# A change to a kernel

A Trainium2 kernel in raw Bass. Each change is traced through the code before it is run; then its result is given, and at the end why.

## The inputs

From the reference program:

~~~python
D_MODEL = 1024
BATCH = 1
SEQ = 1024
DEPTH = 2
DEC_BATCH = 1
DEC_SEQ = 32
PAST_LEN = 512
CHUNK = 64
N_A = DEPTH // 2
N_B = DEPTH - N_A
GLA_HEADS = 4
GLA_DK = D_MODEL // 2 // GLA_HEADS
GLA_DV = D_MODEL // GLA_HEADS
GLA_GATE_RANK = 16
GLA_TAU = 16.0
MLA_HEADS = 8
NOPE_DIM = 128
ROPE_DIM = 64
V_DIM = 128
Q_RANK = 512
KV_RANK = 256
ROPE_THETA = 10000.0
Q_BLOCK = 128
D_FF = 2816
CONV_W = 3
EPS = 1e-6
kernel_name = "yoco_gla_mla_convglu_stream_step"
_drawn_inputs = setup_inputs
def setup_inputs(seed: int = 0) -> dict:
    key = jax.random.key(seed)
    ks = iter(jax.random.split(key, 40))
    def nrm(shape, scale=1.0):
        return scale * jax.random.normal(next(ks), shape, jnp.float32)
    def gain(shape):
        return 1.0 + nrm(shape, 0.02)
    dk, dv = GLA_HEADS * GLA_DK, GLA_HEADS * GLA_DV
    return {
        "x_prompt": nrm((BATCH, SEQ, D_MODEL)),
        "x_sample": nrm((DEC_BATCH, DEC_SEQ, D_MODEL)),
        "state_gla": nrm((N_A, DEC_BATCH, GLA_HEADS, GLA_DK, GLA_DV)),
        "state_ffn_conv": nrm((DEPTH, DEC_BATCH, CONV_W - 1, D_FF)),
        "cache_mla_ckv": nrm((DEC_BATCH, PAST_LEN, KV_RANK)),
        "cache_mla_kpe": nrm((DEC_BATCH, PAST_LEN, ROPE_DIM)),
        "norm_mix": gain((DEPTH, D_MODEL)),
        "norm_ffn": gain((DEPTH, D_MODEL)),
        "w_ffn_in": nrm((DEPTH, D_MODEL, 2 * D_FF), D_MODEL ** -0.5),
        "ffn_conv_w": nrm((DEPTH, CONV_W, D_FF), CONV_W ** -0.5),
        "ffn_conv_b": nrm((DEPTH, D_FF), 0.02),
        "w_ffn_out": nrm((DEPTH, D_FF, D_MODEL), 0.5 * D_FF ** -0.5),
        "w_gla_in": nrm((N_A, D_MODEL, 2 * dk + 2 * dv), D_MODEL ** -0.5),
        "w_gla_a1": nrm((N_A, D_MODEL, GLA_GATE_RANK), D_MODEL ** -0.5),
        "w_gla_a2": nrm((N_A, GLA_GATE_RANK, dk), GLA_GATE_RANK ** -0.5),
        "b_gla_a": nrm((N_A, dk), 0.1),
        "gla_out_norm": gain((N_A, GLA_DV)),
        "w_gla_out": nrm((N_A, dv, D_MODEL), 0.5 * dv ** -0.5),
        "w_mla_dq": nrm((N_B, D_MODEL, Q_RANK), D_MODEL ** -0.5),
        "mla_q_norm": gain((N_B, Q_RANK)),
        "w_mla_uq": nrm((N_B, Q_RANK, MLA_HEADS * (NOPE_DIM + ROPE_DIM)), Q_RANK ** -0.5),
        "mla_qn_norm": gain((N_B, NOPE_DIM)),
        "mla_qp_norm": gain((N_B, ROPE_DIM)),
        "w_mla_out": nrm((N_B, MLA_HEADS * V_DIM, D_MODEL), 0.5 * (MLA_HEADS * V_DIM) ** -0.5),
        "kv_stream_norm": gain((D_MODEL,)),
        "w_mla_dkv": nrm((D_MODEL, KV_RANK + ROPE_DIM), D_MODEL ** -0.5),
        "mla_kv_norm": gain((KV_RANK,)),
        "w_mla_ukv": nrm((KV_RANK, MLA_HEADS * (NOPE_DIM + V_DIM)), KV_RANK ** -0.5),
        "mla_kn_norm": gain((NOPE_DIM,)),
        "mla_kp_norm": gain((ROPE_DIM,)),
    }
def setup_inputs(seed=0):
    import zlib
    import numpy as np
    out = dict(_drawn_inputs(seed))
    spreads = {}
    factors = {'cache_mla_kpe': 3.42,
     'ffn_conv_b': 6.778,
     'gla_out_norm': 8.0,
     'mla_q_norm': 8.0,
     'mla_qn_norm': 8.0,
     'mla_qp_norm': 30.233,
     'kv_stream_norm': 2.774,
     'mla_kv_norm': 3.056,
     'mla_kn_norm': 8.0,
     'mla_kp_norm': 9.134}
    for name, (base, spread) in spreads.items():
        noise = np.random.default_rng([zlib.crc32(name.encode()), seed]).standard_normal(out[name].shape)
        drawn = base * np.exp(spread * noise) if base else spread * noise
        out[name] = __import__('jax').numpy.asarray(drawn.astype(out[name].dtype))
    for name, factor in factors.items():
        out[name] = (out[name] * factor).astype(out[name].dtype)
    return out
~~~

## The kernel

This version passes the check below. Parts that the changes do not touch are left out, as marked.

~~~python
from contextlib import ExitStack
import numpy as np
import concourse.bass as bass
from concourse import mybir
F32 = mybir.dt.float32
F32R = mybir.dt.float32r
U32 = mybir.dt.uint32
ALU = mybir.AluOpType
ACT = mybir.ActivationFunctionType
AX = mybir.AxisListType
P = 128
D = 1024
KD = D // P
SEQ, DEC, PAST = 1024, 32, 512
T = SEQ + DEC
TC = T // 3
NCH = T // TC
EPS = 1e-6
GH, DK, DV, GRANK = 4, 128, 256, 16
GRP = 128
NG = SEQ // GRP
LEVELS = (64, 32, 16, 8, 4, 2, 1)
TAU = 16.0
MH, NOPE, ROPE, QR, KVR = 8, 128, 64, 512, 256
# ... lines 25 to 28 left out
SCALE = float(NOPE + ROPE) ** -0.5
MASKED = -1e30
FF = 2816
NF = FF // P
NFG = NF // 2
# ... lines 34 to 40 stand in the diff
HK = KD // 2
QB = HK * P
WC = 2048
TOK = [(t * P, P) for t in range(NG)] + [(SEQ, DEC)]
# ... lines 45 to 48 left out
def constants():
# ... lines 50 to 52 left out
    for m in range(P):
        half, first, r = ROPE // 2, m // ROPE * ROPE, m % ROPE
# ... lines 55 to 62 left out
    half = ROPE // 2
# ... lines 64 to 67 left out
def build(nc, A, O):
    ctx = ExitStack()
    with ctx:
        base = (nc.sbuf_base + 31) // 32 * 32
        def at(name, shape, col, dt=F32):
# ... lines 73 to 137 left out
        T_AT = {"T3": (R, R + HB), "T4": (R + 7 * HB, R + 2 * HB),
                "T1": (R + 6 * HB, R + 3 * HB), "T2": (R + 5 * HB, R + 4 * HB)}
        t_hi = {n: at(f"{n}hi", [P, HK, TH], a, F32R) for n, (a, _) in T_AT.items()}
# ... lines 141 to 147 left out
        GA_AT = [T_AT[n] for n in ("T2", "T2", "T1")]
        fahi = [at(f"fahi{i}", [P, 2, T], GA_AT[i][0], F32R) for i in range(NG2)]
        falo = [at(f"falo{i}", [P, 2, T], GA_AT[i][1], F32R) for i in range(NG2)]
        fa32 = [at(f"fa32{i}", [P, 2, T], GA_AT[i][1]) for i in range(NG2)]
# ... lines 152 to 228 left out
        def nth(name, n):
            return SECOND[name][1] + n
        def S(name):
            name = SECOND[name][0] if name in SECOND else name
            if name not in sems:
                sems[name] = ctx.enter_context(nc.semaphore(name))
            return sems[name]
        def apart(dve):
            dve.memset(scrap[:, :], 0.0)
        def chunk(c0, it=None, pairs=0):
            dyn = 0 if it is None else it * (2 * pairs)
            half = 0 if it is None else it * pairs
            return c0 % 2, c0 + dyn, c0 // 2 + 1 + half, c0
        def act_split(act, c, cols, bufs=None):
            slot, n, loads, _ = c
            hi, raw, _ = bufs or (whi[slot], wraw[slot], wlo[slot])
            act.wait_ge(S(f"w_loaded{slot}"), 32 * loads)
            act.activation(hi[:, 0:cols], raw[:, 0:cols], ACT.Copy).then_inc(S("w_hi"), 1)
        def pool_split(pool, c, cols, bufs=None):
            slot, n, loads, _ = c
            hi, raw, lo = bufs or (whi[slot], wraw[slot], wlo[slot])
            pool.wait_ge(S("w_hi"), n + 1)
            pool.tensor_tensor(lo[:, 0:cols], raw[:, 0:cols],
                               hi[:, 0:cols].bitcast(F32), ALU.subtract).then_inc(S("w_lo"), 1)
        def split_parts(who, c, parts=range(4), n_parts=4):
# ... lines 254 to 280 left out
        A_BANKS, B_BANKS, C_BANKS = (0, 1, 2), (3, 4, 5), (6, 7)
        END_BANKS = (6, 3, 4, 5)
# ... lines 283 to 389 left out
        def norm_lo_dve(dve, m, j, ks=range(POOL_LO, KD)):
            for k in ks:
                dve.wait_ge(S("h_hi"), KD * (NCH * m + j) + k + 1)
                dve.tensor_tensor(like_raw(hl[:, k, tc(j)], m, j), raw_row(m, j, k),
                                  like_raw(hh[:, k, tc(j)].bitcast(F32), m, j), ALU.subtract).then_inc(S("h_lo_dve"), 1)
# ... lines 395 to 399 left out
        def down_norm_dve(dve, before, n, m, row, banks, after=None, first=0):
# ... lines 401 to 417 left out
        def norm_lo_pool(pool, m, j, k):
            pool.wait_ge(S("h_hi"), KD * (NCH * m + j) + k + 1)
            pool.tensor_tensor(like_raw(hl[:, k, tc(j)], m, j), raw_row(m, j, k),
                               like_raw(hh[:, k, tc(j)].bitcast(F32), m, j), ALU.subtract).then_inc(S("h_lo"), 1)
# ... lines 422 to 446 left out
        def down_pe(pe, c, before, a_hi, a_lo, bufs=None, ready=None, banks=C_BANKS,
                    after=None, by_chunk=True):
# ... lines 449 to 452 left out
            for i in range(KD * NCH):
# ... lines 454 to 456 left out
                pe.wait_ge(S("down_added"), before + i + (1 if i < 2 else 3 - len(banks)))
# ... lines 458 to 468 left out
        def down_dve(dve, before, banks=C_BANKS, by_chunk=True):
# ... lines 470 to 472 left out
        def sums_after(pe, n):
            def after(i):
# ... lines 475 to 487 left out
        def ORDER(f):
            return ("P1", "P2", "P3", "P6", "P5", "P7", "P4") if f == 1 else ("P1", "P2", "P6", "P5", "P7", "P4", "P3")
        FIRST_BANKS = (6, 7, 4, 5, 0, 1)
        first_left = h32[:, 0, TH:T]
        hhf = at("hhf", [P, KD * T], H, F32R)
# ... lines 493 to 506 stand in the diff
            return nth(name, layer * (a * NU + b * ND) + (a * (f - 1) if f < NF else a * NU + b * (f - NF)) + n)
        def xblock(name):
            if name[0] == "T":
                return t_hi[name][:, :, :], t_raw[name], t_lo[name][:, :, :]
            rows = slice(0, HK) if name == "X11" else slice(HK, KD)
            cols = slice(TH, T) if name == "X22" else slice(0, TH)
            return hh[:, rows, cols], h32[:, rows, cols], hl[:, rows, cols]
        def side(n, f):
            cols = slice(TH, TH + QB)
            if n == "S3" and f % 2:
                return fcr[:, QB:2 * QB], fc[:, 0:QB], fcr[:, 0:QB]
            if n == "S4":
                at_ = (2 * (f % 2) + 1) * T + TH
                return hh[:, 2 * (f % 2), cols], hf32[:, at_:at_ + QB], hh[:, 2 * (f % 2) + 1, cols]
            r_ = 0 if n == "S2" else 2
            return hl[:, r_, cols], h32[:, r_ + 1, cols], hl[:, r_ + 1, cols]
        def quarter(w, n, f):
            if f < NF:
                return w[:, n * QB:(n + 1) * QB].rearrange("p (k n) -> p k n", k=HK)
            return w[:, n // 2 * 2 * QB:(n // 2 + 1) * 2 * QB].rearrange("p (k b n) -> p b k n", b=2, n=P)[:, n % 2, :, :]
        def unit_chunk(c0, f):
            return chunk(c0 + f + (f >= NF))
# ... lines 529 to 542 stand in the diff
        def sum_bank(f):
            return U_EARLY if f % 2 == 0 else U_SUM
        def two(bank):
            return ps[:, bank:bank + 2, 0:HH]
        def two_of(v):
            return v.rearrange("p (s n) -> p s n", s=2)
        def a_rows(f):
            return hf32[:, f % 2 * 2 * T:(f % 2 + 1) * 2 * T].rearrange("p (b t) -> p b t", b=2)[:, :, TH:T]
# ... lines 551 to 583 left out
        def sp_t_out(sp, layer, q):
            sp.wait_ge(S("t_sum"), nth("t_sum", T_SUMS * layer + 4 + 4 * q + 4))
            sp.dma_start(A["s_t"][q], h32[:, 0:HK, TH:T]).then_inc(S("t_stored"), 16)
        def sp_block(sp, layer, name, part):
            n = LOADS.index((name, part))
            if A_LOADS * layer + n >= 2:
                before, count = load_count(layer, n - 2)
                sp.wait_ge(S(before), nth(before, count))
            if name[0] == "T":
                sp.wait_ge(S("t_stored"), nth("t_stored", 16 * (NT * layer + 4 * part + 4)))
                src = A["s_t"][4 * part:4 * part + 4, :, ("T1", "T3", "T2", "T4").index(name), :].rearrange("q p t -> p q t")
            else:
                odd = name == "X11"
                sp.wait_ge(S(f"a_stored{int(odd)}"), nth(f"a_stored{int(odd)}", 16 * (NFG * layer + 4 * part + 4 + (not odd))))
# ... lines 598 to 600 left out
            sp.dma_start(xblock(name)[1], src).then_inc(S(sem), 16)
        def sp_a_in(sp, layer, g):
            n = LOADS.index(("group", g))
            before, count = load_count(layer, n - 2)
            if A_LOADS * layer + n >= 2:
                sp.wait_ge(S(before), nth(before, count))
            for i in range(2):
                stored = NFG if g else (1, NFG - 2)[i]
                sp.wait_ge(S(f"a_stored{i}"), nth(f"a_stored{i}", 16 * (NFG * layer + stored)))
            sem, _ = load_count(layer, n)
            f0, f1 = group_tiles(g)
            sp.dma_start(fa32[g][:, :, :], A["s_a"][f0:f1 + 1:f1 - f0].rearrange("q p t -> p q t")).then_inc(S(sem), 16)
        def sp_x_in(sp, layer, p):
            sem = f"x_back{p % 2}"
            if p >= 2:
                sp.wait_ge(S(sem), nth(sem, 16 * (2 * layer + 1)))
# ... lines 617 to 619 left out
        def sp_ffn(sp, layer, c0, b0):
            def prod(f, n):
                sp.wait_ge(S("prod"), cnt("prod", layer, f, n))
# ... lines 623 to 629 left out
            if layer == 1:
                sp.wait_ge(S("turned"), ROUND_END[NS - 1])
# ... lines 632 to 661 left out
            sp_block(sp, layer, "X21", 0)
            sp_next_w(sp, layer, c0, f + 2, 0)
            sp_a_out(sp, layer, f - 1)
            prod(f, 6)
            sp_next_w(sp, layer, c0, f + 2, 1)
            prod(f, 7)
            sp_x_in(sp, layer, 1)
            sp.wait_ge(S("conv"), NF * layer + NF - 1)
            sp_x_in(sp, layer, 2)
# ... lines 671 to 677 stand in the diff
            sp_block(sp, layer, "T2", 0)
            for part in range(2):
                sp_next_w(sp, layer, c0, f + 3, part)
            for f in range(NF, NF + ND):
                last = f == NF + ND - 1
                refill = f == NF + 3
                for n in range(1, 8):
                    if n in (2, 7) or refill or last and n in (3, 4):
                        prod(f, n)
# ... lines 687 to 711 left out
        def product(bank, w, x, more=False):
# ... lines 713 to 721 left out
        def pe_unit_ffn(pe, layer, c, f):
# ... lines 723 to 731 left out
            def p1():
# ... lines 733 to 735 left out
                product(U_SUM, w_in(0), x_part(0, 0)).then_inc(S("prod"), 1)
            def p2():
                if f == 1:
                    pe.wait_ge(S("gate_taken"), 2 * layer + 1)
                else:
                    pe.wait_ge(S("summed"), cnt("summed", layer, f, -(f > 2)))
                product(U_DOWN, w_in(1), x_part(HK, 0)).then_inc(S("prod"), 1)
            def p6():
                pe.wait_ge(S("s_lo"), cnt("s_lo", layer, f, 2 if f == 1 else 1))
                pe.wait_ge(S("snap"), cnt("snap", layer, f, 1))
                if f == 1:
                    pe.wait_ge(S("t_lo_dve"), nth("t_lo_dve", T_LOS * layer + 1))
                product(U_SUM, w_extra(0), t_part("T2"), True).then_inc(S("prod"), 1)
            def p5():
                pe.wait_ge(S("s_lo"), cnt("s_lo", layer, f, 3 if f == 1 else 2))
                if f == 1:
                    pe.wait_ge(S("t_lo_dve"), nth("t_lo_dve", T_LOS * layer + 2))
                else:
                    pe.wait_ge(S("summed"), cnt("summed", layer, f, 0))
                product(U_SIDE, w_in(2), t_part("T1")).then_inc(S("prod"), 1)
            def p7():
                pe.wait_ge(S("s_lo"), cnt("s_lo", layer, f, 3))
                pe.wait_ge(S("snap"), cnt("snap", layer, f, 2))
                if f == 1:
                    pe.wait_ge(S("t_lo_dve"), nth("t_lo_dve", T_LOS * layer + 3))
                product(U_SUM, w_extra(1), t_part("T3"), True).then_inc(S("prod"), 1)
            def p4():
                pe.wait_ge(S("summed"), cnt("summed", layer, f, 1))
                if f == 1:
                    pe.wait_ge(S("t_lo_dve"), nth("t_lo_dve", T_LOS * layer + 4))
                product(U_DOWN, w_in(3), t_part("T4")).then_inc(S("prod"), 1)
            def p3():
                if f == 1:
                    pe.wait_ge(S("gate_taken"), 2 * layer + 2)
                    pe.wait_ge(S("s_lo"), cnt("s_lo", layer, f, 2))
                    product(U_EARLY, w_extra(2), x_part(HK, TH)).then_inc(S("prod"), 1)
                else:
                    pe.wait_ge(S("summed"), cnt("summed", layer, f, 2))
                    product(U_SIDE, w_extra(2), x_part(HK, TH), True).then_inc(S("prod"), 1)
# ... lines 775 to 777 left out
        def pe_unit_down(pe, layer, c, f, b0):
# ... lines 779 to 789 left out
            def p1():
                pe.wait_ge(S("w_lo"), c[1] + 1)
                low_ready("X11")
                if f > NF + 1:
                    pe.wait_ge(S("summed"), cnt("summed", layer, f - 2, 7))
                product(a, w_in(0), x_in("X11")).then_inc(S("prod"), 1)
            def p2():
# ... lines 797 to 799 left out
                else:
                    pe.wait_ge(S("summed"), cnt("summed", layer, f - 1, 7 if f == NF + 1 else 2))
                product(U_DOWN, w_in(1), x_in("X21")).then_inc(S("prod"), 1)
            def p6():
                low_ready("T2")
                pe.wait_ge(S("s_lo"), cnt("s_lo", layer, f, 1))
                pe.wait_ge(S("summed"), cnt("summed", layer, f, 1))
                product(a, w_extra("S2"), x_in("T2"), True).then_inc(S("prod"), 1)
            def p5():
                low_ready("T1")
                pe.wait_ge(S("s_lo"), cnt("s_lo", layer, f, 2))
                product(U_SIDE, w_in(2), x_in("T1")).then_inc(S("prod"), 1)
# ... lines 812 to 818 stand in the diff
                pe.wait_ge(S("s_lo"), cnt("s_lo", layer, f, 4))
                pe.wait_ge(S("summed"), cnt("summed", layer, f, 3 if f == NF else 4))
                product(U_SIDE, w_extra("S4"), x_in("X22"), True).then_inc(S("prod"), 1)
            def p4():
                low_ready("T4")
                if f == NF:
                    pe.wait_ge(S("summed"), cnt("summed", layer, f, 2))
                    product(U_DOWN, w_in(3), x_in("T4")).then_inc(S("prod"), 1)
                else:
                    pe.wait_ge(S("summed"), cnt("summed", layer, f, 5))
                    product(a, w_in(3), x_in("T4"), True).then_inc(S("prod"), 1)
            products = {"P1": p1, "P2": p2, "P3": p3, "P4": p4, "P5": p5, "P6": p6, "P7": p7}
            for name in down_order(f):
# ... lines 832 to 843 stand in the diff
                for k in range(2):
                    last = mm3(ps[:, FIRST_BANKS[i % 6], 0:TC], [v[:, k, m * P:(m + 1) * P] for v in wv],
# ... lines 846 to 854 stand in the diff
                pe_unit_ffn(pe, layer, unit_chunk(c0, f), f)
            pe_down_first(pe, layer, group_chunk(c0, 0), 24 * b0)
            for f in range(NF, NF + ND):
                pe_unit_down(pe, layer, unit_chunk(c0, f), f, b0)
            pe.wait_ge(S("summed"), cnt("summed", layer, NF + ND - 1, 6))
            pe_down_ffn(pe, layer, group_chunk(c0, 1), 24 * (b0 + 1), 1, banks=LATE_BANKS)
            pe_down_ffn(pe, layer, group_chunk(c0, 2), 24 * (b0 + 2), 2,
                        after=y_after(pe) if layer else sums_after(pe, 2), banks=C_BANKS if layer else END_BANKS)
        def act_ffn(act, layer, c0, m):
# ... lines 864 to 873 left out
            def t_high(n, name):
                act.wait_ge(S("t_sum"), nth("t_sum", T_SUMS * layer + n))
                act.activation(t_hi[name][:, :, :], t_raw[name], ACT.Copy).then_inc(S("t_hi"), 1)
# ... lines 877 to 885 left out
            def up_first():
                act.wait_ge(S("up_mm"), layer + 1)
                act.wait_ge(S("a_stored0"), nth("a_stored0", 16 * NFG * layer))
# ... lines 889 to 892 left out
            def snap(f, n):
                act.wait_ge(S("prod"), cnt("prod", layer, f, ORDER(f).index(("P1", "P6", "P7")[n]) + 1))
                if n == (1 if f == 2 else 0):
                    act.wait_ge(S("row_zeros"), layer + 1)
                    act.wait_ge(S("conv"), NF * layer + f - 1)
                    state_in(f)
                if n == 2:
                    act.wait_ge(S(f"a_stored{f % 2}"), nth(f"a_stored{f % 2}", 16 * (NFG * layer + f // 2)))
                    if 3 <= f <= 2 * NT + 2:
                        q, last = (f - 3) // 2, 2 if f % 2 else 4
                        act.wait_ge(S("t_sum"), nth("t_sum", T_SUMS * layer + 4 + 4 * q + last))
                dst = a_rows(f)[:, 0, :] if n == 2 else fg[f % 2][:, 2 + n * TH:2 + (n + 1) * TH]
                if (f, n) == (2, 0):
                    dst = first_left
                act.activation(two_of(dst), two(U_SUM), ACT.Copy).then_inc(S("snap"), 1)
            def gelu(f):
                act.wait_ge(S("conv"), NF * layer + f + 1)
                act.activation(fc[:, :], fc[:, :], ACT.Gelu).then_inc(S("gelu"), 1)
            def side_hi(f, name):
                n = {"S2": 3, "S3": 3, "S4": 4}[name]
                act.wait_ge(S("s_sum"), cnt("s_sum", layer, f, n))
                hi, raw, _ = side(name, f)
                act.activation(hi, raw, ACT.Copy).then_inc(S("s_hi"), 1)
            def w_hi_side(f):
                slot = unit_chunk(c0, f)[0]
                act.wait_ge(S("s_sum"), cnt("s_sum", layer, f, 3))
                act.activation(whi[slot][:, 2 * QB:], wraw[slot][:, 2 * QB:], ACT.Copy).then_inc(S("s_hi"), 1)
            def block_hi(name, part):
                hi, raw, _ = xblock(name)
                sem, count = load_count(layer, LOADS.index((name, part)))
                act.wait_ge(S(sem), nth(sem, count))
                act.activation(hi, raw, ACT.Copy).then_inc(S("t_hi"), 1)
# ... lines 925 to 931 stand in the diff
            gate_first()
            t_high(2, "T2")
            up_first()
            snap(1, 0)
            t_high(3, "T3")
            w_hi_in(2)
            t_high(4, "T4")
# ... lines 939 to 953 left out
            block_hi("X11", 0)
            a_high(0)
            snap(NF - 1, 2)
            block_hi("X21", 0)
            w_hi_in(NF)
            gelu(NF - 1)
            block_hi("T1", 0)
            side_hi(NF, "S2")
# ... lines 962 to 968 stand in the diff
                if f == NF + 4:
                    block_hi("X11", 1)
                    block_hi("X21", 1)
                    side_hi(f, "S2")
                    block_hi("T2", 1)
                    block_hi("T1", 1)
                    w_hi_side(f)
                    block_hi("T3", 1)
                    side_hi(f, "S3")
                    side_hi(f, "S4")
                    block_hi("X22", 1)
                    block_hi("T4", 1)
                    continue
                side_hi(f, "S2")
                w_hi_side(f)
                side_hi(f, "S3")
                side_hi(f, "S4")
            act_split(act, group_chunk(c0, 1), WC)
            a_high(1)
            a_high(2)
# ... lines 989 to 995 stand in the diff
                s2, s3, s4 = [v.rearrange("p (k n) -> p k n", k=HK) for v in (
                    [raw[:, n * QB:(n + 1) * QB] for n in range(3)] if f < NF else
                    [side(n, f)[1] for n in ("S2", "S3", "S4")])]
                dve.wait_ge(S(f"w_loaded{slot}"), 32 * loads)
                if 2 < f < NF:
# ... lines 1001 to 1013 stand in the diff
                if f in (NF, NF + 1):
                    stored = f"a_stored{f % 2}"
                    dve.wait_ge(S(stored), nth(stored, 16 * NFG * (layer + 1)))
                dve.tensor_tensor(s4, w[1], s2, ALU.subtract).then_inc(S("s_sum"), 1)
            def pair_sum(q, name):
                f1, f2 = 2 * q + 1, 2 * q + 2
                n = ("T1", "T3", "T2", "T4").index(name)
                t1, t3, t2, t4 = [h32[:, k, TH:T] for k in range(HK)]
# ... lines 1022 to 1024 left out
                if name == "T1":
                    dve.wait_ge(S("t_stored"), nth("t_stored", 16 * (NT * layer + q)))
                    dve.wait_ge(S("glu"), NF * layer + f2 + 1)
                if name == "T4":
                    dve.wait_ge(S("t_sum"), nth("t_sum", T_SUMS * layer + 4 + 4 * q + 3))
                dve.tensor_tensor(out, x, y, ALU.subtract).then_inc(S("t_sum"), 1)
            def t_sum(name):
                x11, x21, x12, x22 = [t_raw[n] for n in ("T3", "T4", "T1", "T2")]
                if name == "T1":
# ... lines 1034 to 1036 left out
                    dve.tensor_tensor(x12, x12, x11, ALU.subtract).then_inc(S("t_sum"), 1)
                elif name == "T2":
                    dve.wait_ge(S("t_sum"), nth("t_sum", T_SUMS * layer + 1))
                    dve.tensor_tensor(x22, x22, x12, ALU.subtract).then_inc(S("t_sum"), 1)
                elif name == "T3":
                    dve.wait_ge(S("t_sum"), nth("t_sum", T_SUMS * layer + 2))
                    dve.tensor_tensor(x11, x22, x11, ALU.subtract).then_inc(S("t_sum"), 1)
                else:
                    dve.wait_ge(S("t_sum"), nth("t_sum", T_SUMS * layer + 2))
                    dve.tensor_tensor(x21, x21, x22, ALU.subtract).then_inc(S("t_sum"), 1)
            def t_low(name, n):
                dve.wait_ge(S("t_hi"), nth("t_hi", T_HIS * layer + n))
                dve.tensor_tensor(t_lo[name][:, :, :], t_raw[name], t_hi[name][:, :, :].bitcast(F32),
                                  ALU.subtract).then_inc(S("t_lo_dve"), 1)
            def low(lo, raw, hi, cols):
                return dve.tensor_tensor(lo[:, cols], raw[:, cols], hi[:, cols].bitcast(F32), ALU.subtract)
            def w_low_in(f):
                slot, n, _, _ = unit_chunk(c0, f)
                dve.wait_ge(S("w_hi"), n + 1)
                dve.wait_ge(S("w_lo"), n)
                dve.wait_ge(S("s_sum"), cnt("s_sum", layer, f, 4))
                low(wlo[slot], wraw[slot], whi[slot], slice(0, 2 * QB)).then_inc(S("w_lo"), 1)
            def w_low_extra(f):
                dve.wait_ge(S("s_hi"), cnt("s_hi", layer, f, 1))
                low(s_lo[f % 2], s_raw[f % 2], s_hi[f % 2], slice(0, 3 * QB)).then_inc(S("s_lo"), 2)
            def w_low_side(f):
                slot = unit_chunk(c0, f)[0]
                dve.wait_ge(S("s_hi"), cnt("s_hi", layer, f, 2))
                low(wlo[slot], wraw[slot], whi[slot], slice(2 * QB, 4 * QB)).then_inc(S("s_lo"), 1)
            def gate_left(f):
                v = two_of(fg[f % 2][:, 2:2 + TH])
                dve.wait_ge(S("snap"), cnt("snap", layer, f, 1))
                dve.wait_ge(S("prod"), cnt("prod", layer, f, 2))
                if f == 2:
                    dve.wait_ge(S("conv"), NF * layer + 1)
                dve.tensor_tensor(v, two_of(first_left) if f == 2 else v, two(U_DOWN), ALU.add).then_inc(S("summed"), 1)
            def up_right(f):
                left, right = [two_of(a_rows(f)[:, n, :]) for n in range(2)]
                dve.wait_ge(S("snap"), cnt("snap", layer, f, 3))
                dve.tensor_tensor(right, left, two(U_SIDE), ALU.add).then_inc(S("summed"), 1)
            def up_left(f):
                left = two_of(a_rows(f)[:, 0, :])
                dve.wait_ge(S("prod"), cnt("prod", layer, f, ORDER(f).index("P4") + 1))
                dve.wait_ge(S("summed"), cnt("summed", layer, f, 3 if f == 1 else 2))
                dve.tensor_tensor(left, left, two(U_DOWN), ALU.add).then_inc(S("summed"), 1)
            def gate_right(f):
                v = two_of(fg[f % 2][:, 2 + TH:2 + T])
                if f == 1:
                    dve.wait_ge(S("snap"), cnt("snap", layer, f, 2))
                    dve.wait_ge(S("prod"), cnt("prod", layer, f, ORDER(f).index("P5") + 1))
                    dve.tensor_tensor(v, v, two(U_EARLY), ALU.add).then_inc(S("conv_step"), 1)
                    dve.wait_ge(S("conv_step"), STEPS(0))
                else:
                    dve.wait_ge(S("prod"), cnt("prod", layer, f, ORDER(f).index("P3") + 1))
                dve.tensor_tensor(v, v, two(U_SIDE), ALU.add).then_inc(S("summed"), 1)
            def STEPS(f):
                return 3 * (NF * layer + f) + layer + 1
            def conv(f, between=None):
                g, s_ = fg[f % 2], sm[f % 2]
                steps = STEPS(f)
                if f:
                    dve.wait_ge(S("summed"), cnt("summed", layer, f, 4))
# ... lines 1099 to 1117 left out
                dve.scalar_tensor_tensor(fc[:, SEQ:T], s_[:, 0:DEC], cv[:, f:f + 1], fc[:, SEQ:T],
                                         ALU.mult, ALU.add).then_inc(S("conv"), 1)
# ... lines 1120 to 1125 left out
            def block_lo(name, part):
                hi, raw, lo = xblock(name)
                wait_hi(dve, layer, name, part)
                dve.tensor_tensor(lo, raw, hi.bitcast(F32), ALU.subtract).then_inc(S("t_lo_dve"), 1)
            def side_lo(f, name):
                dve.wait_ge(S("s_hi"), cnt("s_hi", layer, f, {"S2": 1, "S3": 3, "S4": 4}[name]))
                hi, raw, lo = side(name, f)
                dve.tensor_tensor(lo, raw, hi.bitcast(F32), ALU.subtract).then_inc(S("s_lo"), 1)
            def x_ready(p):
                sem = f"x_back{p % 2}"
                dve.wait_ge(S(sem), nth(sem, 16 * (2 * layer + p // 2 + 1)))
            def into_x(f, n):
                p, name = (f - NF) % 4, down_order(f)[n - 1]
                places = {"P1": [(0, 0, sum_bank(f))], "P2": [(0, 0, U_DOWN)], "P6": [(0, 1, sum_bank(f))],
                          "P5": [(1, 1, U_SIDE)], "P7": [(1, 1, sum_bank(f))], "P3": [(0, 1, U_SIDE)],
                          "P4": [(1, 0, sum_bank(f))]}[name]
                if f == NF and name in ("P7", "P4"):
                    places = [(1, 0, sum_bank(f)), (1, 1, sum_bank(f))] if name == "P7" else [(1, 0, U_DOWN)]
                dve.wait_ge(S("summed"), cnt("summed", layer, f, n - 1))
                dve.wait_ge(S("prod"), cnt("prod", layer, f, n))
                for m, half, bank in places:
                    row = two_of(xT[:, PAIRS[p][m], half * TH:(half + 1) * TH])
                    last = dve.tensor_tensor(row, row, two(bank), ALU.add)
                last.then_inc(S("summed"), 1)
            def first_add(i):
# ... lines 1151 to 1157 stand in the diff
                for i in tiles:
                    first_add(i)
            dve.wait_ge(S("x_spilled"), nth("x_spilled", 16 * NCH * (layer + 1)))
            for i in range(2):
                last = dve.memset(fg[i][:, 0:2], 0.0)
            last.then_inc(S("row_zeros"), 1)
            s_sums(1)
            t_sum("T1")
            t_sum("T2")
# ... lines 1167 to 1189 left out
            for f in range(3, NF):
                gate_left(f)
                glu(f - 1)
                if f < NF - 1:
                    s_sums(f + 1)
                else:
                    block_lo("X11", 0)
                pair = (f - 3) // 2 if f % 2 and f <= 2 * NT + 1 else None
                if pair is not None:
                    pair_sum(pair, "T1")
# ... lines 1200 to 1207 stand in the diff
                gate_right(f)
                if f < NF - 1:
                    conv(f)
            conv(NF - 1, lambda: first_adds(0, 1))
# ... lines 1212 to 1214 left out
            s_sums(NF)
            first_adds(10, 11, 12, 13)
            w_low_in(NF)
            first_adds(14, 15, 16)
            block_lo("T1", 0)
# ... lines 1220 to 1226 stand in the diff
            for f in range(NF, NF + ND):
# ... lines 1228 to 1237 stand in the diff
                    w_low_in(f + 1)
                    into_x(f, 6)
                    into_x(f, 7)
# ... lines 1241 to 1259 stand in the diff
                    s_sums(f + 1)
                    into_x(f, 6)
# ... lines 1262 to 1274 stand in the diff
                else:
                    if more:
                        w_low_in(f + 1)
                    into_x(f, 5)
                    into_x(f, 6)
                into_x(f, 7)
            down_dve(dve, 24 * (b0 + 1), LATE_BANKS)
            if layer == 0:
                down_norm_dve(dve, 24 * (b0 + NG2 - 1), 2, 2, None, END_BANKS, scale_first)
# ... lines 1284 to 1290 left out
        def pool_ffn(pool, layer, c0, m):
            def low(lo, raw, hi, cols):
                return pool.tensor_tensor(lo[:, cols], raw[:, cols], hi[:, cols].bitcast(F32), ALU.subtract)
            def w_low_in(f):
                slot, n, _, _ = unit_chunk(c0, f)
                pool.wait_ge(S("w_hi"), n + 1)
                pool.wait_ge(S("s_sum"), cnt("s_sum", layer, f, 4))
                low(wlo[slot], wraw[slot], whi[slot], slice(0, 2 * QB)).then_inc(S("w_lo"), 1)
            def w_low_first(f):
                pool.wait_ge(S("s_hi"), cnt("s_hi", layer, f, 1))
                low(s_lo[f % 2], s_raw[f % 2], s_hi[f % 2], slice(0, QB)).then_inc(S("s_lo"), 1)
            def w_low_side(f):
                slot = unit_chunk(c0, f)[0]
                pool.wait_ge(S("s_hi"), cnt("s_hi", layer, f, 2))
# ... lines 1305 to 1319 stand in the diff
            norm_pool(pool, 1 + 2 * layer, m)
            pool.wait_ge(S("w_lo"), c0 + 3)
            for f in range(2, NF):
                if f > 2:
                    w_low_in(f)
                w_low_first(f)
                w_low_side(f)
# ... lines 1327 to 1332 stand in the diff
            group_split(2)
        def blocks(v, hl_, n=T):
            return v[:, 0:n].rearrange("p (b t) -> p b t", t=2 * hl_)
        def level_cols(hl_):
# ... lines 1337 to 1344 left out
        def z_bank_free(who, j, h):
            u = GH * j + h
            if j and h >= 2:
                who.wait_ge(S("qk_sb"), 2 * j + h - 3)
            elif u >= 2:
                before = u - 2 if j < 2 else u - 4
                who.wait_ge(S("z_min"), before + 1)
# ... lines 1352 to 1370 left out
        def pe_gla_head(pe, h, banks, after=None):
# ... lines 1372 to 1480 left out
            down_pe(pe, gc(h, 3), h * 24, [gahi[:, i, :] for i in range(2)], [galo[:, i, :] for i in range(2)],
                    ready=ga_ready, after=after, banks=banks)
# ... lines 1483 to 1668 left out
        def dve_gla_head(dve, h, final, between=None):
# ... lines 1670 to 2104 left out
        def dve_unit(dve, i):
            p, kind, hp, j = PREP[i]
            bank = unit_bank(i)
            if PREP[i] in HILO:
                n_, cols = HILO.index(PREP[i]), unit_cols(kind, j)
                square, raw = sq_buf(p, kind, hp)[:, cols], unit_buf(p, kind, hp)[:, cols]
# ... lines 2111 to 2227 left out
        UP = [0, 1, 2, 8, 3, 4, 5, 6, 7]
        FIRST = [0, 7, 6, 5, 4, 3, 8, 2, 1]
        STEPS = [(h, t) for h in range(MH) for t in (UP if h % 2 else UP[::-1] if h else FIRST)]
        NS = len(STEPS)
# ... lines 2232 to 2285 left out
        def wait_split(who, part, kind, n):
            at_ = SPLITS.index((kind, n))
            if part == "lo" and (kind, n) in FIRST_LO:
                who.wait_ge(S("first_lo"), nth("first_lo", FIRST_LO.index((kind, n)) + 1))
            else:
                who.wait_ge(S(f"att_{part}"), at_ + 1 - (len(FIRST_LO) if part == "lo" and at_ >= 3 else 0))
        def pe_att(pe):
# ... lines 2293 to 2296 left out
            def score(s):
# ... lines 2298 to 2302 left out
                if s == 0:
                    wait_split(pe, "lo", "k", h)
                if s % 9 == 0:
                    wait_split(pe, "lo", "q", h)
                    wait_split(pe, "lo", "p", h)
# ... lines 2308 to 2346 left out
            def fill(s, place):
                p = s // 18 - 1
                for i in fill_part(s, place):
                    if (p, i) == (0, 0):
                        free(7)
                    if i == 0:
                        pe.wait_ge(S("o_lo"), 18 * (p + 1) if s < NS else NS - 9 + 3)
                        wait_split(pe, "lo", "mo", p)
                    if s < NS:
                        pe.wait_ge(S("down_added"), 2 + fill_before(p) + i)
                    else:
                        pe.wait_ge(S("exp"), NS - 1)
# ... lines 2359 to 2373 left out
            after = sums_after(pe, 3)
            for i in range(LAST_FILL, KD * NCH):
                if i % KD == 0:
                    pe.wait_ge(S("o_lo"), NS - 9 + (3, 7, 9)[i // KD])
                if last_bank(i) == 6:
                    pe.wait_ge(S("o_lo"), NS)
# ... lines 2380 to 2455 left out
        def dve_att(dve):
# ... lines 2457 to 2461 left out
            for s in range(NS + 2):
                if s < NS:
# ... lines 2464 to 2468 left out
                    if t < NG:
                        dve.memset(flat[0:64, c0 + nk - 64:c0 + nk], MASKED).then_inc(S("masked"), 1)
                        dve.wait_ge(S("masked"), sum(t_ < NG for _, t_ in STEPS[:s + 1]))
# ... lines 2472 to 2477 left out
                if s >= 2:
                    h, t = STEPS[s - 2]
                    q0, m, k0, nk = ATT[t]
                    o = h // 2 % 2
# ... lines 2482 to 2488 stand in the diff
                    h, t = STEPS[s]
                    q0, m, k0, nk = ATT[t]
                    dve.wait_ge(S("exp"), s + 1)
                    dve.reciprocal(rl[0:m, two], ls[0:m, two]).then_inc(S("rl"), 1)
# ... lines 2493 to 2502 left out
        def pool_att(pool):
            for kind, n in SPLITS:
                if (kind, n) in FIRST_LO:
                    continue
                out, raw, hi = {"k": (akl, akraw, akh), "q": (aql, aqraw, aqh), "p": (apl, apraw, aph),
                                "mo": (mol, moraw, moh)}[kind]
                wait_split(pool, "hi", kind, n)
                lo_pieces(pool, 4, out[n % 2], raw[n % 2], hi[n % 2]).then_inc(S("att_lo"), 1)
# ... lines 2511 to 2748 left out
        def dve_mla(dve):
            for i in (1, 2):
                scale_dve(dve, i)
            for r_ in range(3):
                dve.wait_ge(S("latent_hi"), r_ + 1)
                cached = slice(SEQ, SEQ + PAST)
                src, hi, lo = (ps[:, C_BANKS[r_], 0:PAST], chi[:, r_, cached], clo[:, r_, cached]) if r_ < 2 else \
# ... lines 2756 to 2888 left out
        Y_UNITS = []
        for u, (t, half) in enumerate(Y_TILES):
            name = "y_sb_d" if u in (15, 17) else "y_sb_a"
            Y_UNITS.append((t, half, name, 1 + sum(v[2] == name for v in Y_UNITS)))
        def y_pe(pe, u):
            t, half, _, _ = Y_UNITS[u]
# ... lines 2895 to 2903 left out
        def y_after(pe):
            def after(i):
# ... lines 2906 to 3100 left out
    for name, shape in OUTPUTS:
        O[name] = nc.dram_tensor("out_" + name, shape, F32, kind="ExternalOutput").ap()
    for name, shape in SCRATCH:
# ... lines 3104 to 3107 left out
~~~

## The check

Each version is built for the chip and then run in the instruction-level simulator with its race detector on. The run must end, and the outputs must be finite and agree with the reference within bounds. A version can fail by a data race, a semaphore race, a deadlock, NaN or inf, wrong values, a read of memory that it has not written, or a refusal by the build. The simulator fills memory that was never written with NaN and refuses most reads of bytes that still belong to an earlier tile.

## Change 1, to the kernel above

~~~diff
--- before.py
+++ after.py
@@ -34,7 +34,7 @@
 ND = 8
 NT = ND
 NG2 = 3
-NLO = NG2
+NLO = 2 * NG2 + 1
 NU = NF - 1
 TH = T // 2
 HH = TH // 2
@@ -493,14 +493,17 @@
         hf32 = at("hf32", [P, KD * T], H)
         LATE_BANKS = (2, 3, 0, 1, 4, 5)
         PAIRS = ((3, 4), (0, 1), (2, 5), (6, 7))
-        ROWS = [m for pair in PAIRS for m in pair]
-        LOADS = [("X11", 0), ("group", 0), ("X21", 0), ("T1", 0), ("T3", 0), ("T4", 0), ("X22", 0), ("T2", 0),
+        def first_tile(i):
+            return PAIRS[i // (2 * NCH)][i % 2], i % (2 * NCH) // 2
+        LOADS = [("X11", 0), ("group", 0), ("X21", 0), ("T1", 0), ("T4", 0), ("X22", 0), ("T3", 0), ("T2", 0),
                  ("X11", 1), ("X21", 1), ("T2", 1), ("T1", 1), ("T3", 1), ("X22", 1), ("T4", 1), ("group", 1), ("group", 2)]
-        LOW_DVE = [("X11", 0), ("X21", 0), ("T1", 0), ("T3", 0), ("X22", 0), ("T2", 0), ("T4", 0),
+        LOW_DVE = [("X11", 0), ("T1", 0), ("X22", 0), ("T4", 0), ("T2", 0), ("T3", 0),
                    ("X11", 1), ("X21", 1), ("T2", 1), ("T1", 1), ("T3", 1), ("X22", 1), ("T4", 1)]
-        LOW_POOL = [("group", 0), ("group", 1), ("group", 2)]
+        LOW_POOL = [("group", 0, 0), ("group", 0, 1), ("X21", 0, 1), ("group", 1, 0), ("group", 1, 1),
+                    ("group", 2, 0), ("group", 2, 1)]
+        HIGHS = [(name, part, half) for name, part in LOADS for half in ((0, 1) if name == "group" else (1,))]
         PER = {"prod": (7, 7), "summed": (4, 7), "s_sum": (4, 4), "s_hi": (2, 4), "s_lo": (3, 4), "snap": (3, 0)}
-        T_HIS, T_LOS, T_SUMS = 4 + len(LOADS), 4 + len(LOW_DVE), 4 + 4 * NT
+        T_HIS, T_LOS, T_SUMS = 4 + len(HIGHS), 4 + len(LOW_DVE), 4 + 4 * NT
         A_LOADS = len(LOADS)
         def cnt(name, layer, f, n):
             a, b = PER[name]
@@ -529,14 +532,14 @@
         def group_chunk(c0, g):
             return chunk(c0 + (NF if g == 0 else NF + ND + g))
         def down_order(f):
-            return ("P1", "P2", "P5", "P6", "P3", "P7", "P4") if f == NF else ("P1", "P2", "P6", "P5", "P7", "P3", "P4")
-        def wait_hi(who, layer, name, part):
-            who.wait_ge(S("t_hi"), nth("t_hi", T_HIS * layer + 4 + LOADS.index((name, part)) + 1))
-        def wait_lo(pe, layer, name, part):
+            return ("P1", "P2", "P5", "P4", "P6", "P3", "P7") if f == NF else ("P1", "P2", "P6", "P5", "P7", "P3", "P4")
+        def wait_hi(who, layer, name, part, half=1):
+            who.wait_ge(S("t_hi"), nth("t_hi", T_HIS * layer + 4 + HIGHS.index((name, part, half)) + 1))
+        def wait_lo(pe, layer, name, part, half=1):
             if (name, part) in LOW_DVE:
                 pe.wait_ge(S("t_lo_dve"), nth("t_lo_dve", T_LOS * layer + 4 + LOW_DVE.index((name, part)) + 1))
             else:
-                pe.wait_ge(S("a_lo"), NLO * layer + LOW_POOL.index((name, part)) + 1)
+                pe.wait_ge(S("a_lo"), NLO * layer + LOW_POOL.index((name, part, half)) + 1)
         def load_count(layer, i):
             n = A_LOADS * layer + i
             return f"a_loaded{n % 2}", 16 * (n // 2 + 1)
@@ -671,7 +674,7 @@
             sp_block(sp, layer, "T1", 0)
             sp.wait_ge(S("conv"), NF * (layer + 1))
             sp_x_in(sp, layer, 3)
-            for name in ("T3", "T4", "X22"):
+            for name in ("T4", "X22", "T3"):
                 sp_block(sp, layer, name, 0)
             sp_a_out(sp, layer, f)
             sp.wait_ge(S("down_mm"), 24 * (b0 + 1))
@@ -812,7 +815,7 @@
             def p7():
                 low_ready("T3")
                 pe.wait_ge(S("s_lo"), cnt("s_lo", layer, f, 3))
-                pe.wait_ge(S("summed"), cnt("summed", layer, f, 4 if f == NF else 3))
+                pe.wait_ge(S("summed"), cnt("summed", layer, f, 5 if f == NF else 3))
                 product(a, w_extra("S3"), x_in("T3"), True).then_inc(S("prod"), 1)
             def p3():
                 low_ready("X22")
@@ -832,12 +835,13 @@
                 products[name]()
         def pe_down_first(pe, layer, c, before):
             wv = w_views(c[0], 0, 2, D)
-            wait_lo(pe, layer, "group", 0)
+            wait_lo(pe, layer, "group", 0, 0)
             pe.wait_ge(S("w_lo"), c[1] + 1)
             pe.wait_ge(S("snap"), cnt("snap", layer, NF, 0))
             for i in range(KD * NCH):
-                m, j = ROWS[i // NCH], i % NCH
+                m, j = first_tile(i)
                 if i == 2:
+                    wait_lo(pe, layer, "group", 0, 1)
                     pe.wait_ge(S("summed"), cnt("summed", layer, NF, 0))
                 if i >= 6:
                     pe.wait_ge(S("down_added"), 2 + before + i - 5)
@@ -846,9 +850,11 @@
                                (fahi[0][:, k, tc(j)], falo[0][:, k, tc(j)]), k == 0, k == 1)
                 last.then_inc(S("down_mm"), 1)
         def pe_down_ffn(pe, layer, c, before, g, after=None, banks=C_BANKS):
-            wait_lo(pe, layer, "group", g)
+            def half_ready(j):
+                if j < 2:
+                    wait_lo(pe, layer, "group", g, j)
             down_pe(pe, c, before, [fahi[g][:, k, :] for k in range(2)],
-                    [falo[g][:, k, :] for k in range(2)], after=after, banks=banks)
+                    [falo[g][:, k, :] for k in range(2)], ready=half_ready, after=after, banks=banks)
         def pe_ffn(pe, layer, c0, b0, n, m):
             pe_ffn_start(pe, chunk(c0), n, m, b0)
             for f in range(1, NF):
@@ -925,7 +931,9 @@
             def a_high(g):
                 sem, count = load_count(layer, LOADS.index(("group", g)))
                 act.wait_ge(S(sem), nth(sem, count))
-                act.activation(fahi[g][:, :, :], fa32[g][:, :, :], ACT.Copy).then_inc(S("t_hi"), 1)
+                for half in range(2):
+                    cols = slice(half * TH, (half + 1) * TH)
+                    act.activation(fahi[g][:, :, cols], fa32[g][:, :, cols], ACT.Copy).then_inc(S("t_hi"), 1)
             w_hi_in(1)
             w_hi_sums(1)
             t_high(1, "T1")
@@ -962,7 +970,7 @@
             w_hi_side(NF)
             side_hi(NF, "S3")
             side_hi(NF, "S4")
-            for name in ("T3", "T4", "X22", "T2"):
+            for name in ("T4", "X22", "T3", "T2"):
                 block_hi(name, 0)
             for f in range(NF + 1, NF + ND):
                 w_hi_in(f)
@@ -989,7 +997,7 @@
             act_split(act, group_chunk(c0, 2), WC)
         def dve_ffn(dve, layer, c0, b0, m):
             cv = par[:, 1 + layer, :]
-            def s_sums(f):
+            def s_sums(f, between=None):
                 slot, _, loads, _ = unit_chunk(c0, f)
                 w = [quarter(wraw[slot], n, f) for n in range(4)]
                 raw = s_raw[f % 2]
@@ -1001,13 +1009,15 @@
                     dve.wait_ge(S("prod"), cnt("prod", layer, f - 1, 0))
                 if f == NF:
                     dve.wait_ge(S("t_stored"), nth("t_stored", 16 * NT * (layer + 1)))
-                if f > NF:
-                    dve.wait_ge(S("prod"), cnt("prod", layer, f - 1, down_order(f - 1).index("P6") + 1))
                 if f == NF + 1:
                     dve.wait_ge(S("glu"), NF * (layer + 1))
                 dve.tensor_tensor(s3, w[0], w[2], ALU.subtract).then_inc(S("s_sum"), 1)
                 dve.wait_ge(S("s_sum"), cnt("s_sum", layer, f, 1))
                 dve.tensor_tensor(w[2], w[2], w[3], ALU.add).then_inc(S("s_sum"), 1)
+                if between is not None:
+                    between()
+                if f > NF:
+                    dve.wait_ge(S("prod"), cnt("prod", layer, f - 1, down_order(f - 1).index("P6") + 1))
                 dve.wait_ge(S("s_sum"), cnt("s_sum", layer, f, 2))
                 dve.tensor_tensor(s2, w[2], w[0], ALU.subtract).then_inc(S("s_sum"), 1)
                 dve.wait_ge(S("s_sum"), cnt("s_sum", layer, f, 3))
@@ -1151,7 +1161,7 @@
                 if i % (2 * NCH) == 0:
                     x_ready(i // (2 * NCH))
                 dve.wait_ge(S("down_mm"), 24 * b0 + i + 1)
-                m, j = ROWS[i // NCH], i % NCH
+                m, j = first_tile(i)
                 dve.tensor_tensor(xT[:, m, tc(j)], xT[:, m, tc(j)], ps[:, FIRST_BANKS[i % 6], 0:TC], ALU.add)\
                    .then_inc(S("down_added"), 1)
             def first_adds(*tiles):
@@ -1200,8 +1210,6 @@
                     pair_sum(pair, "T3")
                 up_right(f)
                 up_left(f)
-                if f == NF - 1:
-                    block_lo("X21", 0)
                 if pair is not None:
                     pair_sum(pair, "T2")
                     pair_sum(pair, "T4")
@@ -1220,7 +1228,6 @@
             first_adds(17, 18, 19, 20, 21, 22, 23)
             side_lo(NF, "S2")
             w_low_side(NF)
-            block_lo("T3", 0)
             side_lo(NF, "S3")
             side_lo(NF, "S4")
             block_lo("X22", 0)
@@ -1228,10 +1235,11 @@
                 more = f + 1 < NF + ND
                 if f == NF:
                     into_x(f, 1)
+                    block_lo("T4", 0)
+                    into_x(f, 2)
                     block_lo("T2", 0)
-                    into_x(f, 2)
                     into_x(f, 3)
-                    block_lo("T4", 0)
+                    block_lo("T3", 0)
                     into_x(f, 4)
                     s_sums(f + 1)
                     into_x(f, 5)
@@ -1241,19 +1249,24 @@
                     continue
                 side_lo(f, "S2")
                 if f == NF + 4:
+                    into_x(f, 1)
                     block_lo("T1", 1)
-                    into_x(f, 1)
-                    block_lo("T3", 1)
                 w_low_side(f)
                 if f != NF + 4:
                     into_x(f, 1)
+                else:
+                    block_lo("T3", 1)
                 side_lo(f, "S3")
-                side_lo(f, "S4")
+                if f != NF + 4:
+                    side_lo(f, "S4")
+                into_x(f, 2)
+                if f == NF + 3:
+                    s_sums(f + 1, lambda: into_x(f, 3))
+                else:
+                    into_x(f, 3)
                 if f == NF + 4:
+                    side_lo(f, "S4")
                     block_lo("X22", 1)
-                into_x(f, 2)
-                into_x(f, 3)
-                if f == NF + 4:
                     into_x(f, 4)
                     block_lo("T4", 1)
                     into_x(f, 5)
@@ -1262,13 +1275,14 @@
                     w_low_in(f + 1)
                     into_x(f, 7)
                     continue
-                if more:
+                if f == NF + 3:
+                    w_low_in(f + 1)
+                elif more:
                     s_sums(f + 1)
                 into_x(f, 4)
                 if f == NF + 3:
                     block_lo("X11", 1)
                     into_x(f, 5)
-                    w_low_in(f + 1)
                     block_lo("X21", 1)
                     into_x(f, 6)
                     block_lo("T2", 1)
@@ -1305,15 +1319,20 @@
                 low(wlo[slot], wraw[slot], whi[slot], slice(2 * QB, 4 * QB)).then_inc(S("s_lo"), 1)
             def w_low_last(f):
                 low(s_lo[f % 2], s_raw[f % 2], s_hi[f % 2], slice(QB, 3 * QB)).then_inc(S("s_lo"), 1)
-            def quarters(hi, raw, lo):
-                for k in range(hi.shape[1]):
-                    for half in range(hi.shape[2] // TH):
-                        cols = slice(half * TH, (half + 1) * TH)
+            def a_low(g):
+                hi, raw, lo = fahi[g], fa32[g], falo[g]
+                for half in range(2):
+                    cols = slice(half * TH, (half + 1) * TH)
+                    wait_hi(pool, layer, "group", g, half)
+                    for k in range(2):
                         last = pool.tensor_tensor(lo[:, k, cols], raw[:, k, cols], hi[:, k, cols].bitcast(F32), ALU.subtract)
+                    last.then_inc(S("a_lo"), 1)
+            def x_low():
+                hi, raw, lo = xblock("X21")
+                wait_hi(pool, layer, "X21", 0)
+                for k in range(HK):
+                    last = pool.tensor_tensor(lo[:, k, :], raw[:, k, :], hi[:, k, :].bitcast(F32), ALU.subtract)
                 last.then_inc(S("a_lo"), 1)
-            def a_low(g):
-                wait_hi(pool, layer, "group", g)
-                quarters(fahi[g], fa32[g], falo[g])
             def group_split(g):
                 pool.wait_ge(S("w_lo"), group_chunk(c0, g)[1])
                 pool_split(pool, group_chunk(c0, g), WC)
@@ -1327,6 +1346,8 @@
                 w_low_last(f)
             group_split(0)
             a_low(0)
+            pool.wait_ge(S("conv"), NF * (layer + 1))
+            x_low()
             group_split(1)
             a_low(1)
             a_low(2)
@@ -2482,7 +2503,7 @@
                     dve.wait_ge(S("o_hi"), s - 1)
                     dve.tensor_tensor(ol[o][:, h % 2, q0:q0 + m], ps[:, 6, 0:m],
                                       oh[o][:, h % 2, q0:q0 + m].bitcast(F32), ALU.subtract).then_inc(S("o_lo"), 1)
-                early = s < NS and STEPS[s][1] == NG
+                early = s < NS
                 if early:
                     add(s, 1)
                 if s < NS:
~~~

### Trace

Step 1. The hunks in order.
- `NLO` goes from 3 to 7.
- `ROWS` becomes `first_tile`. `LOADS`, `LOW_DVE` and `LOW_POOL` are reordered or split, `HIGHS` is new, and `T_HIS` follows `HIGHS`.
- `down_order(NF)` becomes P1 P2 P5 P4 P6 P3 P7. `wait_hi` and `wait_lo` gain `half`.
- SP loads T4, X22, T3. P7 of unit NF waits `summed` 5.
- `pe_down_first` uses `first_tile` and waits for half 1 at i == 2. `pe_down_ffn` passes `half_ready`.
- `a_high` copies in two halves. ACT orders T4, X22, T3, T2.
- `s_sums` gains `between`, and its P6 wait moves later.
- `first_add` uses `first_tile`. `block_lo` calls for X21, T3, T4, T2 move.
- Units NF+3 and NF+4 are reordered on DVE.
- Pool: `a_low` in halves, and a new `x_low` after a `conv` wait.
- `dve_att`: `early` holds for every s < NS.

Step 2. Do the `t_hi` counts match the ACT stream? `HIGHS` is X11, group 0 half 0, group 0 half 1, X21, T1, T4, X22, T3, T2, then X11, X21, T2, T1, T3, X22, T4, and two halves each of groups 1 and 2. ACT runs `block_hi("X11", 0)`, `a_high(0)` (two increments), X21, T1, then `("T4", "X22", "T3", "T2")`. At NF+4 it runs X11, X21, T2, T1, T3, X22, T4, and finally `a_high(1)`, `a_high(2)`. That is 17 + 3 = 20 in both, in the same order.

Step 3. Does `t_lo_dve` match `LOW_DVE`? DVE runs X11 in the f = 21 trip, T1 after first_adds 14 to 16, then X22. Unit NF runs T4, T2, T3. Part 1 is X11, X21, T2 in NF+3, then T1, T3, X22, T4 in NF+4. That is thirteen entries in list order.

`a_lo` on Pool runs group 0 twice, X21 once, group 1 twice, group 2 twice: 7 = `NLO`. The key for X21 is `("X21", 0, 1)`, which the default `half=1` finds.

Step 4. SP: T4 has load index 4, X22 5, T3 6, T2 7, the order of issue. Could T4 now land while unit 21 still reads T4? ORDER(21) puts P4 sixth and P3 seventh, and `prod(f, 7)` is waited before `sp_x_in(sp, layer, 1)`, ahead of these loads. Both T3 and T4 are free by then.

Step 5. The first down product. Tiles 0..5 are now (3,0),(4,0),(3,1),(4,1),(3,2),(4,2), and tile 23 is (7,2). Each group of six still covers one pair, so `x_ready(i // 6)` guards the right rows, and PE and DVE share the function. Tiles 0 and 1 read columns 0..351, inside half 0 (0..527). Tile 2 reads 352..703, and the new wait at i == 2 covers half 1. Banks `FIRST_BANKS[i % 6]` stay put.

Step 6. Halves: `fa32` and `falo` share a start, so Pool overwrites raw half 0 while ACT may read raw half 1. Columns 0..527 and 528..1055 are disjoint, and half 0 is released only by ACT's own increment. Pool's increment sits on the second k. Each core keeps to its own partitions and takes instructions in turn, so completion of the last covers both.

`half_ready` is handed to `down_pe`, whose call is in omitted lines. The chunk-major pattern `i // KD` elsewhere fits an argument j; with j = 0 and 1 the columns are covered as in step 5, and j = 2 needs no more.

Step 7. `x_low`: who orders its write of hl rows 4..7, columns 0..527? P2 of unit 21 read those. X21's load sits on SP after waits for unit 21 products (partly omitted), ACT's hi write follows the load, and `wait_hi(pool, layer, "X21", 0)` follows ACT. Can the `conv` wait lock? conv(21) calls first_adds(0, 1), which need PE tiles 0 and 1, which need group 0 half 0, and `a_low(0)` precedes the wait on Pool. No cycle. All operands are in SBUF, legal for GpSimd. P2 of unit NF then waits `a_lo` through `wait_lo`.

Step 8. Unit NF (22, bank a = U_EARLY).
- P4 waits `summed` 2, so U_DOWN has been read for P2.
- P6 waits `summed` 1, after P1 was read from a.
- P3 waits `summed` 3: into_x(3) is P5 on U_SIDE.
- P7 waits `summed` 5: into_x(5) is P6 on a.

Every rewritten bank is drained first. Sums: a gives P1, P1+P6, P1+P6+P7; U_SIDE gives P5, P5+P3; P4 goes alone to (1,0). Those sets are unchanged.

DVE: into_x(1), T4, into_x(2), T2, into_x(3), T3, into_x(4), s_sums(23). The last waits `prod` 5 (P6), which needs T2 low, `s_lo` 1 and `summed` 1, all earlier. P7's T3 low is earlier too. P2 of unit 23 waits `summed(NF, 7)`, which covers U_DOWN and is reachable.

Step 9. The moved wait in `s_sums`. S3 and w[2] are written before P6 of f-1 is known done. S3 alternates: fc for odd f, row 2/3 storage for even f, so its last reader is P7 of f-2. DVE itself waited for all seven products of f-2 in into_x(f-2, 7). S2 is single, and its write still comes after the P6 wait. The w[2] update waits `s_sum` 1, and s2 waits `s_sum` 2; those same-engine dependencies keep semaphores, and for s2, which reads the new w[2], the Trainium skill's VectorE page says that DRAIN does not protect it.

Step 10. Unit NF+3: s_sums(26) calls into_x(25, 3) inside. That waits `summed` 2 (into_x(2) is just before) and P6, whose S2 low is done. `w_low_in(26)` now precedes into_x(4). It needs ACT's w_hi_in(26), which follows ACT's side copies of unit 25; those need s_sum counts already given. ACT does X11 and X21 only after it. The slot's former low weights belonged to unit 24, wholly drained. P1 of unit 26 still needs X11 low, issued later on DVE before into_x(26, 1).

Step 11. Unit NF+4: S2, into_x(1), T1, w_low_side, T3, S3, into_x(2), into_x(3), S4, X22, into_x(4), T4. PE needs by turn: P6 `summed` 1; P5 T1 and `s_lo` 2; P7 T3, `s_lo` 3, `summed` 3; P3 X22, `s_lo` 4, `summed` 4; P4 T4, `summed` 5. None of into_x(1..3) waits for a low half written after it. ACT's order T1, w_hi_side, T3, S3, S4, X22 agrees.

Step 12. Attention: `early` for all s puts `add(s, 1)` before the wait on `exp` s+1 and the reciprocal. The question is whether PE's matching fill stands behind something needing rl(s). The PE step body and the rest of the loop are omitted. The before version already did this at every t == NG step, h 0 to 7, which shows the order is possible at those steps only; the printed lines neither close nor break it elsewhere. `fill` itself waits `down_added` of earlier adds, whose order does not change.

Step 13. Weighing: index lists, bank waits and moved low halves close on printed lines. The riskiest new access is Pool's in-place X21 low, closed by `wait_hi(pool, layer, "X21", 0)`. What remains is a possible deadlock through the unprinted attention order or the `ready` call. The forecast is a pass.

Verdict before the run: it passes the check (chance of passing: 82 in 100).

### Result

The version passed the check. It also gave the right result on a Trainium2 chip.

## Why change 1 passed

A near version failed with a data race:

~~~text
RaceCondition: Single-core race (core 0)
WRITE(h32_52) without proper synchronization with prior op READ(hl_51) which is PE instruction #7202, but this WRITE is only synchronized with PE instructions through #7187.
Prior Instruction I-18810 :  PE Matmult out=[dt.float32@ps_set+1536:[[4096, 128], [1, 264]]] in=[dt.float32r@T2hi_119_set+264:[[2112, 128], [1, 264]], dt.float32r@hl_51_set+1584:[[8448, 128], [1, 128]]] start_tensor_calc=False stop_tensor_calc=False tile_size=(128, 128) tile_position=(0, 0) 
[cut]
~~~

From that version to this one:

~~~diff
--- before.py
+++ after.py
@@ -918,6 +918,4 @@
                 n = {"S2": 3, "S3": 3, "S4": 4}[name]
                 act.wait_ge(S("s_sum"), cnt("s_sum", layer, f, n))
-                if name == "S2" and f > NF:
-                    act.wait_ge(S("prod"), cnt("prod", layer, f - 1, down_order(f - 1).index("P6") + 1))
                 hi, raw, _ = side(name, f)
                 act.activation(hi, raw, ACT.Copy).then_inc(S("s_hi"), 1)
@@ -1000,5 +998,5 @@
         def dve_ffn(dve, layer, c0, b0, m):
             cv = par[:, 1 + layer, :]
-            def s_sums(f):
+            def s_sums(f, between=None):
                 slot, _, loads, _ = unit_chunk(c0, f)
                 w = [quarter(wraw[slot], n, f) for n in range(4)]
@@ -1017,4 +1015,8 @@
                 dve.wait_ge(S("s_sum"), cnt("s_sum", layer, f, 1))
                 dve.tensor_tensor(w[2], w[2], w[3], ALU.add).then_inc(S("s_sum"), 1)
+                if between is not None:
+                    between()
+                if f > NF:
+                    dve.wait_ge(S("prod"), cnt("prod", layer, f - 1, down_order(f - 1).index("P6") + 1))
                 dve.wait_ge(S("s_sum"), cnt("s_sum", layer, f, 2))
                 dve.tensor_tensor(s2, w[2], w[0], ALU.subtract).then_inc(S("s_sum"), 1)
@@ -1258,8 +1260,9 @@
                 if f != NF + 4:
                     side_lo(f, "S4")
+                into_x(f, 2)
                 if f == NF + 3:
-                    s_sums(f + 1)
-                into_x(f, 2)
-                into_x(f, 3)
+                    s_sums(f + 1, lambda: into_x(f, 3))
+                else:
+                    into_x(f, 3)
                 if f == NF + 4:
                     side_lo(f, "S4")
~~~

The fragile spot is the S2 buffer of the down units. `side` gives S2's raw sum `h32[:, r_ + 1, cols]` and its low half `hl[:, r_ + 1, cols]`, with `r_` 0. Every unit reuses it, and the message shows a write through `h32_52` colliding with a read through `hl_51`. Its read offset 1584 is row 1 (1056) plus `TH` (528), and the moving operand is `T2hi`: P6 reading S2's low half.

The near version made only ACT wait for P6, before the copy into `hi` (row 0). DVE's earlier `dve.tensor_tensor(s2, w[2], w[0], ALU.subtract)` had no such wait and could overwrite row 1. The pair is likely P6 of unit NF against `s_sums(NF + 1)`: there DVE has only passed `into_x(f, 4)`, while P6 is fifth in `down_order`. The message names neither unit nor the DVE line.

The passing version waits `cnt("prod", layer, f - 1, down_order(f - 1).index("P6") + 1)` on DVE just before that write. The earlier kernel had it before `s3`; moving it down exposes S3 and `w[2]`, not S2. The rule, from message and code, is that the wait must order the first overwriting access, either on the engine that makes it or through a semaphore that this engine itself waits for before it writes; ACT's wait stood behind DVE's write and did not order that write.

The trace in hindsight. The forecast was right. Step 9 decided it: "S2 is single, and its write still comes after the P6 wait" is the line the near run proves necessary. Step 9 errs in "waited for all seven products of f-2 in into_x(f-2, 7)": for f = 23, f-2 is 21, a unit with no `into_x`; there S3 lies in `fc`, and the `glu` wait at `f == NF + 1` guards it. Step 13 ranks Pool's X21 low as riskiest, whereas the near failure lay at S2. Recounted and sound: 20 highs, 13 DVE lows, 7 Pool lows, offsets 352 and 528. Steps 6 (`ready`) and 12 (attention order) rested on left-out lines; the pass settles both doubts.

To carry over. When a wait on a buffer's last reader is moved later or to another engine, list every write that reuses those bytes, including the raw sum sharing storage with a low half, and check that the wait stands before the first of them on the engine that writes, or reaches that engine through a semaphore that it waits for before it writes.
